# A change to a kernel

A Trainium2 kernel in Tile. Each change is traced through the code before it is run; then its result is given, and at the end why.

## The inputs

From the reference program:

~~~python
D_MODEL = 1024
BATCH = 1
SEQ = 256
DEPTH = 2
GRID_W = 64
CTX_LEN = 256
HEAD_DIM = 64
N_MIXERS = 4
GROUP_W = D_MODEL // N_MIXERS
HEADS = GROUP_W // HEAD_DIM
KV_HEADS_A = HEADS // 2
KV_HEADS_D = HEADS // 2
DIFF_DIM = HEAD_DIM // 2
WINDOW = 128
BLOCK_Q = 128
NA_ROWS = 8
NA_COLS = 16
ROPE_BASE = 10000.0
N_EXPERTS = 16
N_EXPERT_GROUPS = 4
EXPERTS_PER_GROUP = N_EXPERTS // N_EXPERT_GROUPS
TOP_K = 2
D_EXPERT = D_MODEL // 2
MOE_BLOCK = 256
ADA_CHUNKS = 6
EPS = 1e-6
NEG = -1e30
F32 = jnp.float32
COL_SIZES = (HEADS * HEAD_DIM, KV_HEADS_A * HEAD_DIM, KV_HEADS_A * HEAD_DIM,
             HEADS * HEAD_DIM, HEADS * HEAD_DIM, HEADS * HEAD_DIM,
             HEADS * 2 * DIFF_DIM, HEADS * 2 * DIFF_DIM, HEADS * HEAD_DIM,
             HEADS * HEAD_DIM, KV_HEADS_D * HEAD_DIM, KV_HEADS_D * HEAD_DIM)
D_IN = sum(COL_SIZES)
kernel_name = "hybrid_headgroup_diffusion_moe_trunk"
_drawn_inputs = setup_inputs
def setup_inputs(seed: int = 0) -> dict:
    key = jax.random.key(seed)
    ks = jax.random.split(key, 23)
    D = D_MODEL
    def nrm(k, shape, s):
        return jax.random.normal(k, shape, jnp.float32) * s
    def gain(k, shape):
        return 1.0 + 0.02 * jax.random.normal(k, shape, jnp.float32)
    return {
        "x": nrm(ks[0], (BATCH, SEQ, D), 1.0),
        "c": nrm(ks[1], (BATCH, D), 1.0),
        "ctx": nrm(ks[2], (BATCH, CTX_LEN, D), 1.0),
        "c_ctx": nrm(ks[3], (D,), 1.0),
        "ada_w": nrm(ks[4], (DEPTH, D, ADA_CHUNKS * D), 0.25 * D ** -0.5),
        "ada_b": nrm(ks[5], (DEPTH, ADA_CHUNKS * D), 0.02),
        "norm_mix_g": gain(ks[6], (DEPTH, D)),
        "norm_ffn_g": gain(ks[7], (DEPTH, D)),
        "w_in": nrm(ks[8], (DEPTH, D, D_IN), D ** -0.5),
        "qk_g_win": gain(ks[9], (DEPTH, 2, HEAD_DIM)),
        "qk_g_na": gain(ks[10], (DEPTH, 2, HEAD_DIM)),
        "qk_g_diff": gain(ks[11], (DEPTH, 2, DIFF_DIM)),
        "qk_g_gqa": gain(ks[12], (DEPTH, 2, HEAD_DIM)),
        "sink_win": nrm(ks[13], (DEPTH, HEADS), 0.5),
        "rpb_na": nrm(ks[14], (DEPTH, HEADS, 2 * NA_ROWS - 1, 2 * NA_COLS - 1), 0.1),
        "lambda_diff": nrm(ks[15], (DEPTH, 4, DIFF_DIM), 0.1),
        "out_gain": gain(ks[16], (DEPTH, D)),
        "w_out": nrm(ks[17], (DEPTH, D, D), D ** -0.5),
        "router_w": nrm(ks[18], (D, N_EXPERTS), D ** -0.5),
        "router_b": nrm(ks[19], (N_EXPERTS,), 0.01),
        "w_gate": nrm(ks[20], (DEPTH, N_EXPERTS, D, D_EXPERT), D ** -0.5),
        "w_up": nrm(ks[21], (DEPTH, N_EXPERTS, D, D_EXPERT), D ** -0.5),
        "w_down": nrm(ks[22], (DEPTH, N_EXPERTS, D_EXPERT, D), D_EXPERT ** -0.5),
    }
def setup_inputs(seed=0):
    import zlib
    import numpy as np
    out = dict(_drawn_inputs(seed))
    spreads = {}
    factors = {'norm_mix_g': 5.553,
     'norm_ffn_g': 3.436,
     'qk_g_win': 8.0,
     'qk_g_na': 8.0,
     'qk_g_diff': 8.0,
     'qk_g_gqa': 8.0,
     'sink_win': 8.0,
     'rpb_na': 6.792,
     'lambda_diff': 4.655,
     'out_gain': 8.0}
    for name, (base, spread) in spreads.items():
        noise = np.random.default_rng([zlib.crc32(name.encode()), seed]).standard_normal(out[name].shape)
        drawn = base * np.exp(spread * noise) if base else spread * noise
        out[name] = __import__('jax').numpy.asarray(drawn.astype(out[name].dtype))
    for name, factor in factors.items():
        out[name] = (out[name] * factor).astype(out[name].dtype)
    return out
~~~

## The kernel

This version passes the check below. Parts that the changes do not touch are left out, as marked.

~~~python
import math
from contextlib import ExitStack, nullcontext
import numpy as np
import concourse.bass as bass
import concourse.tile as tile
from concourse import mybir
from concourse.ap import dram_disjoint_views
from concourse.masks import make_identity
F32 = mybir.dt.float32
F32R = mybir.dt.float32r
F16 = mybir.dt.float16
BF16 = mybir.dt.bfloat16
I32 = mybir.dt.int32
AF = mybir.ActivationFunctionType
OP = mybir.AluOpType
AX = mybir.AxisListType
D = 1024
L = 2
SEQ = 256
CTX = 256
D_IN = 2560
NE = 16
FF = 512
EPS = 1e-6
NEG = -1e30
CAPS = (96, 64)
NA = 3
NC = (0, 3)
NB = ((4, 5, 7, 3, 6, 8, 2, 1, 0), (1, 3, 4, 0, 5, 2, 6, 7, 8))
PK = dict(c=(0, 16), nmg=(16, 16), og=(32, 16), rw=(48, 128), nfg=(176, 16))
PKN = 192
RW = dict(g=(0, 2 * 448), sink=(896, 8), rb=(904, 16), lam=(920, 256))
RWN = 1176
CN = dict(rope=(0, 2 * 192), bm=(384, 64))
CNN = 448
GROUPS = ("C", "B", "A", "D")
CHUNKS = dict(A=("Aq", "Akv"), B=("Bq", "Bk", "Bv"), C=("Cq", "Ck", "Cv"), D=("Dq", "Dkv"))
CH = dict(Aq=0, Akv=256, Bq=512, Bk=768, Bv=1024, Cq=1280, Ck=1536, Cv=1792, Dq=2048, Dkv=2304)
YC = dict(A=0, B=2, C=4, D=6)
def body(tc, a, dbg=None):
    nc = tc.nc
    ctx = ExitStack()
    V, S, G, PE = nc.vector, nc.scalar, nc.gpsimd, nc.tensor
    def pool(name, bufs=1, space=None, stack=None, side=None):
        kw = {} if space is None else dict(space=space)
        if side is not None:
            kw["side"] = side
        return (stack or ctx).enter_context(tc.tile_pool(name=name, bufs=bufs, reuse_waits="tile", **kw))
    const = pool("const")
    dram = pool("dram", space=bass.MemoryType.DRAM)
    small = pool("small", bufs=4)
    ring_a = pool("ring")
    t4k = pool("t4k")
    ps = pool("ps", space=bass.MemoryType.PSUM)
    def psum(tag):
        return ps.tile([128, 512], F32, name=tag, bufs=dict(mm=2, ada=1, tr=2, S=2, o=1)[tag])
    rots = dict()
    def psum_x(tag, l, n):
        if l == 0:
            return psum(tag)
        rots[tag] = rots.get(tag, 0) + 1
        return psum("ada" if rots[tag] % n == 0 else tag)
    jobs = []
    slots_free = []
    rings = {}
    state = dict(emit=0, dma=None)
    issued = []
    used = []
    def add_ring(pl, tag, order):
        rings[tag] = pl
        for i in range(len(order)):
            pl.tile([128, 2048], F32, name=f"w{tag}{i}", bufs=1)
        slots_free.extend((tag, i) for i in order)
        pump()
    def drop_ring(tag):
        assert all(x[0] != tag for x in used)
        slots_free[:] = [x for x in slots_free if x[0] != tag]
    def stream(out, in_):
        with tc.issue_after(state["dma"]) if state["dma"] is not None else nullcontext():
            state["dma"] = nc.sync.dma_start(out, in_).ins
    def pump():
        while slots_free and state["emit"] < len(jobs):
            nm, view, src = jobs[state["emit"]]
            x = slots_free[0]
            if x[0] != "a" and nm[0] not in "eo":
                xs = [y for y in slots_free if y[0] == "a"]
                if not xs:
                    break
                x = xs[0]
            slots_free.remove(x)
            t = rings[x[0]].tile([128, 2048], F32, name=f"w{x[0]}{x[1]}", bufs=1)
            tv = t.rearrange("p (k n) -> p k n", n=view)
            stream(tv, src.rearrange("(k p) n -> p k n", p=128))
            issued.append((nm, x, tv))
            state["emit"] += 1
    def next_w(nm):
        if not issued:
            pump()
        n, tag, t = issued.pop(0)
        assert n == nm, (n, nm)
        used.append(tag)
        return t
    def done_w(n=1):
        for _ in range(n):
            slots_free.append(used.pop(0))
        pump()
    ada_q = []
    def jobs_ada(n):
        for _ in range(n):
            l, cg, k = ada_q.pop(0)
            jobs.append((f"ada{l}{cg}", 2048, a["ada_w"][l, 128 * k:128 * k + 128, 2048 * cg:2048 * cg + 2048]))
    for l in range(L):
        for cg in range(3):
            ada_q.extend((l, cg, k) for k in range(8))
    ada_run = list(ada_q)
    jobs_ada(8)
    for l in range(L):
        for g in GROUPS:
            for nm in CHUNKS[g]:
                jobs.append((f"in{l}{nm}", 256, a["w_in"][l, :, CH[nm]:CH[nm] + 256]))
                if l == 0:
                    jobs_ada(4)
        for g in GROUPS:
            c0 = 128 * YC[g]
            jobs.append((f"out{l}{g}", 1024, a["w_out"][l, c0:c0 + 256]))
        for e in range(NE + 1):
            for hk in range(2):
# ... lines 128 to 133 left out
    pk = const.tile([128, PKN], F32, name="pk")
    nc.scalar.dma_start(pk, a["pk"])
    rw = const.tile([128, RWN], F32, name="rw")
    cn = const.tile([128, CNN], F32, name="cn")
    def pkv(nm):
        o, n = PK[nm]
        return pk[:, o:o + n]
    def rwv(nm):
        o, n = RW[nm]
        return rw[:, o:o + n]
    sc = const.tile([128, 8, 32], F32, name="sc")
    V.memset(sc, 0.0)
    e1 = small.tile([128, 16], F32, name="c_e", bufs=1)
# ... lines 147 to 150 left out
    X = {}
    def load_X(p, src, n, dma):
        for t in range(n):
            X[t] = p.tile([128, D], F32, name=f"x{t}")
            dma(X[t], src[128 * t:128 * t + 128])
    ident = const.tile([128, 128], F32, name="ident")
    make_identity(nc, ident)
    identr = const.tile([128, 128], F32R, name="identr")
    V.tensor_copy(identr, ident)
    iot = const.tile([128, 128], F32, name="iot")
    G.iota(iot, pattern=[[1, 128]], base=0, channel_multiplier=0, allow_small_or_imprecise_dtypes=True)
    iot1 = const.tile([128, 128], F32, name="iot1")
    G.iota(iot1, pattern=[[1, 128]], base=1, channel_multiplier=0, allow_small_or_imprecise_dtypes=True)
    pcol = const.tile([128, 1], F32, name="pcol")
    G.iota(pcol, pattern=[[1, 1]], base=0, channel_multiplier=1, allow_small_or_imprecise_dtypes=True)
    mhalf = const.tile([128, 32], F32, name="mhalf")
    V.memset(mhalf, -0.5)
    def late_consts():
        C = {}
        nc.scalar.dma_start(rw, bass.AP(tensor=a["rows"].tensor, offset=a["rows"].offset, ap=[[0, 128], [1, RWN]]))
        nc.scalar.dma_start(cn, a["cn"])
        C["upper"] = const.tile([128, 128], BF16, name="upper")
        V.tensor_scalar(C["upper"], iot, pcol, None, op0=OP.is_gt)
        C["ones_b"] = const.tile([128, 128], BF16, name="ones_b")
        V.memset(C["ones_b"], 1.0)
        C["ind2"] = const.tile([128, 2], F32, name="ind2")
# ... lines 177 to 179 left out
        C["selm"] = const.tile([8, 4, 128], F32, name="selm")
# ... lines 181 to 184 left out
        C["tri"] = const.tile([128, 2, 128], F32, name="tri")
        V.tensor_scalar(C["tri"][:, 0], iot, pcol, -NEG, op0=OP.is_gt, op1=OP.mult)
        V.tensor_scalar(C["tri"][:, 1], iot, pcol, -NEG, op0=OP.is_lt, op1=OP.mult)
        C["sel4"] = const.tile([128, 16], F32, name="sel4")
# ... lines 189 to 191 left out
        half = C["half"] = const.tile([128, 2], F32, name="half")
# ... lines 193 to 195 left out
        for nm, n, b in (("rep64", 64, 0), ("rep32", 32, 64)):
            C[nm] = const.tile([128, 128], F16, name=nm)
# ... lines 198 to 200 left out
        C["offs"] = const.tile([128, 2], F32, name="offs")
        V.memset(C["offs"][:, 0:1], 1024.0)
        V.memset(C["offs"][:, 1:2], 2048.0)
        C["tid"] = const.tile([128, 4, 2], F32, name="tid")
# ... lines 205 to 207 left out
        C["tok"] = const.tile([128, 2], F32, name="tok")
        for t in range(2):
            V.tensor_scalar(C["tok"][:, t:t + 1], pcol, 128.0 * t, None, op0=OP.add)
        C["tie"] = const.tile([128, 4, 4], F32, name="tie")
# ... lines 212 to 214 left out
        C["rwp"] = const.tile([128, 8, 32], F32, name="rwp")
        V.memset(C["rwp"], 0.0)
        V.tensor_copy(C["rwp"][:, :, 0:16], pkv("rw").rearrange("p (k e) -> p k e", e=16))
        return C
    def rsqrt(out, x, d, c=1.0):
        V.tensor_scalar(x, x, 1.0 / (d * c * c), EPS / (c * c), op0=OP.mult, op1=OP.add)
        G.tensor_tensor(out, x, mhalf[:x.shape[0], :x.shape[1]], op=OP.pow)
    modT = [const.tile([128, 2, 32], F32, name=f"modT{l}") for l in range(L)]
    amd = dram.tile([32, 512], F32, name="amd")
    acur = {}
    def ada_step(scr):
        l, cg, k = ada_run.pop(0)
        if k == 0:
            acur["p"] = psum("ada")
            ab = acur["b"] = scr.tile([128, 512], F32, name="abr")
            G.memset(ab, 0.0)
            for s in range(2):
                nc.scalar.dma_start(ab[s:128:32], a["ada_b"][l, 2048 * cg:2048 * cg + 2048].rearrange("(c n) -> c n", c=4))
        pa, ab = acur["p"], acur["b"]
        w = next_w(f"ada{l}{cg}")
        for c in range(4):
            PE.matmul(pa[32 * c:32 * c + 32], lhsT=sc[:, k], rhs=w[:, 0, 512 * c:512 * c + 512],
                      start=k == 0, stop=k == 7)
        done_w()
        if k < 7:
            return
        V.tensor_add(ab, pa, ab)
        if cg:
            for s in range(2):
                r0 = ((l * 2 + cg - 1) * 2 + s) * 4
                nc.scalar.dma_start(amd[r0:r0 + 4], ab[s:128:32])
        pt = psum("tr").rearrange("p (q n) -> p q n", n=128)
        for q in range(4):
            PE.transpose(pt[:, q], ab[:, 128 * q:128 * q + 128], ident)
        c0, c1, d0 = ((0, 4, 0), (2, 4, 16), (0, 2, 24))[cg]
        for s in range(2):
            V.tensor_copy(modT[l][:, s, d0:d0 + 4 * (c1 - c0)].rearrange("p (c q) -> p c q", q=4),
                          pt[:, :, 32 * c0 + s:32 * c1:32].rearrange("p q c -> p c q"))
    def mod_row(l, s, which):
        return ((l * 2 + (which - 2) // 2) * 2 + s) * 4 + 2 * (which % 2)
    def bcast(dst, l, s, which, dma=nc.scalar.dma_start):
        r0 = mod_row(l, s, which)
        dma(dst.rearrange("p (r n) -> p r n", r=2), amd[r0:r0 + 2].unsqueeze(0).to_broadcast([128, 2, 512]))
    ropes = const.tile([128, 2, 2, 320], F32, name="ropes")
    lamt = const.tile([128, 4], F32, name="lamt")
    GA = dict(Aq=(0, 64), Ak=(64, 64), Dq=(128, 64), Dk=(192, 64), Cq=(256, 32), Ck=(288, 32), Bq=(320, 64), Bk=(384, 64))
    def gv(l, nm):
        o, n = GA[nm]
        return rw[:, 448 * l + o:448 * l + o + n]
    def tables(l):
        for g in GROUPS:
# ... lines 266 to 277 left out
                    for h in range(2):
                        G.tensor_mul(sw(ropes[:, i, 1, o:o + n])[:, :, h], sw(sinv)[:, :, h], sw(gn)[:, :, 1 - h])
        lam_init = 0.8 - 0.6 * math.exp(-0.3 * l)
        lp = rwv("lam")[:, 128 * l:128 * l + 128].rearrange("p (a b n) -> p a b n", a=2, b=2)
        t = small.tile([128, 2, 32], F32, name="lm", bufs=1)
        V.tensor_mul(t, lp[:, :, 0], lp[:, :, 1])
        V.tensor_reduce(lamt[:, 0:2], t, axis=AX.X, op=OP.add)
        S.activation(lamt[:, 0:2], lamt[:, 0:2], AF.Exp)
        V.tensor_sub(lamt[:, 2:3], lamt[:, 0:1], lamt[:, 1:2])
        V.tensor_scalar(lamt[:, 3:4], lamt[:, 2:3], lam_init, -1.0, op0=OP.add, op1=OP.mult)
        return lam_init
    def stat(t, scr):
        ss = small.tile([128, 2], F32, name="ss")
        junk = scr.tile([128, 512], F32, name="z", bufs=2).bitcast(BF16)
        S.activation(junk, X[t], AF.Square, accum_out=ss[:, 0:1])
        rsqrt(ss[:, 1:2], ss[:, 0:1], D)
        return ss[:, 1:2]
    def make_hT(l, hTh, hTl, scr, ready):
        gs = small.tile([128, 2, 8], F32, name="gs", bufs=1)
        for s in range(2):
            xns = []
            for t in (2 * s, 2 * s + 1):
                ready(t)
                r = stat(t, scr)
                xn = scr.tile([128, D], F32, name="xn", bufs=4)
                V.tensor_scalar(xn, X[t], r, None, op0=OP.mult)
                xns.append(xn)
            V.scalar_tensor_tensor(gs[:, s], modT[l][:, s, 8:16], 1.0, pkv("nmg")[:, 8 * l:8 * l + 8],
                                   op0=OP.add, op1=OP.mult)
            o = slice(256 * s, 256 * s + 256)
            for kp in range(4):
                pt = psum("tr").rearrange("p (k t n) -> p k t n", k=2, t=2)
                f = scr.tile([128, 2, 256], F32, name="hfull", bufs=2)
                for j in range(2):
                    k = 2 * kp + j
                    for t in range(2):
                        PE.transpose(pt[:, j, t], xns[t][:, 128 * k:128 * k + 128], ident)
                for j in range(2):
                    k = 2 * kp + j
                    S.activation(f[:, j], pt[:, j].rearrange("p t n -> p (t n)"), AF.Identity,
                                 bias=modT[l][:, s, k:k + 1], scale=gs[:, s, k:k + 1])
                hh = hTh[:, 2 * kp:2 * kp + 2, o]
                V.tensor_copy(hh, f)
                (V, G)[kp % 2].tensor_sub(hTl[:, 2 * kp:2 * kp + 2, o], f, hh.bitcast(F32))
    SC = 0.125
    cnt = dict(ev=0, lo=0)
    def evac(out, in_, every=3):
        cnt["ev"] += 1
        if cnt["ev"] % every == 0:
            V.tensor_copy(out, in_)
        else:
            S.activation(out, in_, AF.Copy)
    class Mixer:
        def __init__(self, l, need_ctx, lam_init):
            self.l, self.need_ctx, self.lam_init = l, need_ctx, lam_init
            self.Vt, self.q, self.k, self.yT = {}, {}, {}, {}
            self.nq = 512 if need_ctx else 256
            self.pending = []
        def project(self, nm, tiles, done):
            w = next_w(f"in{self.l}{nm}")
            wp = []
            for q in range(4):
                x = self.ws.tile([128, 2, 2, 256], F32R, name="ws", bufs=5)
                r = w[:, 2 * q:2 * q + 2]
                S.activation(x[:, 0], r, AF.Copy)
                cnt["lo"] += 1
                (G if cnt["lo"] % 4 == 0 else V).tensor_sub(x[:, 1], r, x[:, 0].bitcast(F32))
                wp.append(x)
            done_w()
            hh, hl = self.hT
            for t in tiles:
                acc = psum("mm")[:, 0:256]
                c = slice(128 * t, 128 * t + 128)
                for k in range(8):
                    x = wp[k // 2]
                    for i, (lh, rh) in enumerate(((hh, 0), (hl, 0), (hh, 1))):
                        PE.matmul(acc, lhsT=lh[:, k, c], rhs=x[:, rh, k % 2], start=k == 0 and i == 0,
                                  stop=k == 7 and i == 2)
                self.flush()
                later = done(t, acc)
                if later is not None:
                    self.pending.append(later)
                if self.l == 0:
                    ada_step(self.ada)
        def flush(self):
            while self.pending:
                self.pending.pop(0)()
        def heads(self, nm, g, nh, d, rope, isq, v=None):
            l, stg = self.l, self.stg
            tiles = list(range(4)) if (not isq or self.need_ctx) else [0, 1]
            W = nh * d
            o = GA[g][0]
            units = nh if d == 32 or isq else 2 * nh
            nq = self.nq if isq else 512
            tag = "stq" if nq == 256 else "st"
            dst = [self.st.tile([128, 4, nq], F32R, name=tag, bufs=self.nst[tag]) for _ in range(units // 4)]
            def done(t, acc):
                u = stg.tile([128, 256], F32, name="u", bufs=6)[:, :W]
                S.activation(u, acc[:, :W], AF.Copy)
                sq = stg.tile([128, 256], F32, name="sq", bufs=2)[:, :W]
                S.activation(sq, acc[:, :W], AF.Square)
                ss = small.tile([128, 16], F32, name="hss", bufs=4)
                V.tensor_reduce(ss[:, :nh], sq.rearrange("p (h d) -> p h d", d=d), axis=AX.X, op=OP.add)
                if v is not None:
                    S.activation(v[:, t], acc[:, W:256], AF.Copy)
                r = ss[:, 8:8 + nh]
                rsqrt(r, ss[:, :nh], d, SC if isq and d == 64 else 1.0)
                u3 = u.rearrange("p (h d) -> p h d", d=d)
                if rope and t < 2:
                    t2 = stg.tile([128, 256], F32, name="sq", bufs=2)[:, :W]
                    sw = lambda ap: ap.rearrange("p h (b f x) -> p h b f x", b=2, f=2)
                    t3 = t2.rearrange("p (h d) -> p h d", d=d)
                    for h in range(2):
                        sg = (ropes[:, t, 1, o:o + d].rearrange("p (b f x) -> p b f x", b=2, f=2)[:, :, h]
                              .unsqueeze(1).to_broadcast([128, nh, 2, d // 4]))
                        V.tensor_mul(sw(t3)[:, :, :, h], sw(u3)[:, :, :, 1 - h], sg)
                    V.tensor_mul(u3, u3, ropes[:, t, 0, o:o + d].unsqueeze(1).to_broadcast([128, nh, d]))
                    V.tensor_add(u, u, t2)
                else:
                    V.tensor_mul(u3, u3, gv(l, g).unsqueeze(1).to_broadcast([128, nh, d]))
                V.scalar_tensor_tensor(u3, u3, -1.0 if isq else 1.0, r.unsqueeze(2).to_broadcast([128, nh, d]),
                                       op0=OP.mult, op1=OP.mult)
                def later():
                    nb = units // 4
                    hb = nh // nb
                    for b in range(nb):
                        uh = u3[:, hb * b:hb * b + hb]
                        sk = stg.tile([128, 4, 128], F32R, name="sk", bufs=3)
                        if d == 64 and isq:
                            x = sk.rearrange("p h (c x) -> p h c x", c=2)
                            hi, lo, ub = x[:, :, 0], x[:, :, 1], uh
                        else:
                            ub = uh.unsqueeze(2).to_broadcast([128, hb, 2, d])
                            if d == 64:
                                x = sk.rearrange("p (h c) (e x) -> p h c e x", c=2, e=2)
                                hi, lo = x[:, :, 0], x[:, :, 1]
                            elif isq:
                                x = sk.rearrange("p h (e c x) -> p h e c x", c=2, e=2)
                                hi, lo = x[:, :, :, 0], x[:, :, :, 1]
                            else:
                                x = sk.rearrange("p h (c e x) -> p h c e x", c=2, e=2)
                                hi, lo = x[:, :, 0], x[:, :, 1]
                        S.activation(hi, ub, AF.Copy)
                        V.tensor_sub(lo, ub, hi.bitcast(F32))
                        pt = psum("ada" if l else "tr").bitcast(F32R).rearrange("p (q n) -> p q n", n=128)
                        for i in range(4):
                            PE.transpose(pt[:, i], sk[:, i], identr)
                        evac(dst[b][:, :, 128 * t:128 * t + 128], pt)
                return later
            self.project(nm, tiles, done)
            return dst
        def chunks(self, key):
            d = 32 if key == "C" else 64
            nh = 8 if key == "C" else 4
            rope = key != "B"
            self.q[key] = self.heads(key + "q", key + "q", nh, d, rope, True)
            v = self.st.tile([128, 4, 256], F32, name="v", bufs=2)
            if key in "AD":
                self.k[key] = self.heads(key + "kv", key + "k", 2, 64, rope, False, v[:, :, 0:128])
            else:
                self.k[key] = self.heads(key + "k", key + "k", nh, d, rope, False)
                self.project(key + "v", range(4), lambda t, acc: S.activation(v[:, t], acc, AF.Copy) and None)
            self.flush()
            self.Vt[key] = v
        def scores(self, key, unit_q, units_k, t, k0):
            s = psum("S")
            n = len(units_k)
            for i, uk in enumerate(units_k):
                PE.matmul(s[:, k0:512], lhsT=self.q[key][unit_q // 4][:, unit_q % 4, 128 * t:128 * t + 128],
                          rhs=self.k[key][uk // 4][:, uk % 4, k0:512], start=i == 0, stop=i == n - 1)
            return s
        def put_PT(self, p, k0, PT, cols):
            n = (512 - k0) // 128
            pt = psum("tr").rearrange("p (q n) -> p q n", n=128)
            for i in range(n):
                PE.transpose(pt[:, i], p[:, k0 + 128 * i:k0 + 128 * i + 128], ident)
            evac(PT[:, 0:n, cols:cols + 128], pt[:, :n])
        def soft(self, s, t, k0, key, h, z, scale=-1.0):
            nm = small.tile([128, 4], F32, name="nm")
            lat = k0 == 0
            if key == "A" and lat:
                blk = slice(128, 256) if t == 0 else slice(0, 128)
                V.tensor_add(s[:, blk], s[:, blk], C["tri"][:, t])
            if key == "B" and lat:
                bb = self.sm.tile([128, 256], F32, name="bb", bufs=3)
                nc.scalar.dma_start(bb, a["rpbt"][self.l, :, t, h])
                b3 = bb.rearrange("p (r c) -> p r c", c=64)
                V.scalar_tensor_tensor(b3, b3, -1.0, cn[:, 384:448].unsqueeze(1).to_broadcast([128, 4, 64]),
                                       op0=OP.mult, op1=OP.add)
                V.tensor_add(s[:, 0:256], s[:, 0:256], bb)
            V.tensor_reduce(nm[:, 0:1], s[:, k0:512], axis=AX.X, op=OP.min)
            nm_ = nm[:, 0:1]
            if key == "A":
                sk = rwv("sink")[:, 4 * self.l + h:4 * self.l + h + 1]
                V.tensor_scalar(nm[:, 1:2], sk, -1.0, nm_, op0=OP.mult, op1=OP.min)
                nm_ = nm[:, 1:2]
            if scale != -1.0:
                V.tensor_scalar(nm[:, 1:2], nm_, -scale, None, op0=OP.mult)
                nm_ = nm[:, 1:2]
            p = self.sm.tile([128, 512], F32, name="p", bufs=4)
            S.activation(p[:, k0:512], s[:, k0:512], AF.Exp, bias=nm_, scale=scale, accum_out=z)
            if key == "A":
                S.activation(nm[:, 2:3], sk, AF.Exp, bias=nm_)
                V.tensor_add(z, z, nm[:, 2:3])
            return p
        def attend(self, key, st):
            l = self.l
            k0, t0 = 256 * st, 2 * st
            nkc = (512 - k0) // 128
            gqa = key in "AD"
            v = self.Vt[key]
            o = psum("o")
            Z = small.tile([128, 8], F32, name="Z", bufs=2)
            sq = self.sm.tile([128, 512], F32, name="sqo", bufs=1)
            oT = self.sm.tile([128, 512], F32, name="oT", bufs=1)
            for j in range(2):
                PTs = [self.sm.tile([128, 4, 256], F32, name="PT", bufs=self.nPT) for _ in range(2)]
                for tt in range(2):
                    for c in range(2):
# ... lines 497 to 503 left out
                        else:
                            cs = -(32 ** -0.5)
                            p = self.soft(self.scores(key, 2 * h, [2 * h], t, k0), t, k0, key, h, z, cs)
                            lr = small.tile([128, 2], F32, name="lr")
# ... lines 508 to 525 left out
            zr = small.tile([128, 8], F32, name="zr", bufs=2)
            V.reciprocal(zr, Z)
            n2 = small.tile([128, 8], F32, name="n2", bufs=2)
# ... lines 529 to 531 left out
            r = small.tile([128, 8], F32, name="go", bufs=2)
# ... lines 533 to 542 left out
            fs = small.tile([8, 128], F32, name="fs", bufs=2)
# ... lines 544 to 548 left out
            if key not in self.yT:
                self.yT[key] = t4k.tile([128, 2, 2, 256], F32, name="t4k", bufs=4)
# ... lines 551 to 555 left out
        def out_pass(self, keys, w, ts, gate, scr, eng):
            for t in ts:
                for h in range(2):
                    acc = psum("mm")
                    kk = [(key, i) for key in keys for i in range(2)]
                    for n, (key, i) in enumerate(kk):
                        PE.matmul(acc, lhsT=self.yT[key][:, t // 2, i, 128 * (t % 2):128 * (t % 2) + 128],
                                  rhs=w[key][:, i, 512 * h:512 * h + 512], start=n == 0, stop=n == len(kk) - 1)
                    z = scr.tile([128, 512], F32, name="z", bufs=2)
                    V.tensor_mul(z, acc, gate[t // 2][:, 512 * h:512 * h + 512])
                    x = X[t][:, 512 * h:512 * h + 512]
                    eng.tensor_add(x, x, z)
                yield t
    h2d = [dram.tile([512 - 256 * l, D], F32, name=f"h2d{l}") for l in range(L)]
    yd = [dram.tile([1024 - 512 * l, D], F32, name=f"yd{l}") for l in range(L)]
    x1d = dram.tile([256, D], F32, name="x1d")
    class Moe:
        def __init__(self, l, tiles, pers, scr):
            self.l, self.tiles, self.scr = l, tiles, scr
            nt = self.nt = len(tiles)
            CAP = self.CAP = CAPS[l]
            self.posm = pers.tile([128, nt, NE], F32, name="posm")
            self.mx = pers.tile([128, 2], F32, name="mx")
            self.mxi = pers.tile([1, 1], I32, name="mxi")
            self.persistent(pers)
            self.score = scr.tile([128, nt, 16], F32, name="score")
            ns = nt // 2
            self.gs = pers.tile([128, ns, 8], F32, name="gs")
            self.rwm, self.cb = [], scr.tile([128, ns, 16], F32, name="cb")
            for s in range(ns):
                V.scalar_tensor_tensor(self.gs[:, s], modT[l][:, s, 24:32], 1.0, pkv("nfg")[:, 8 * l:8 * l + 8],
                                       op0=OP.add, op1=OP.mult)
                rwm = scr.tile([128, 8, 32], F32, name=f"rwm{s}")
# ... lines 589 to 594 left out
                cc = scr.tile([16, 128], F32, name="cc")
# ... lines 596 to 599 left out
        def persistent(self, pers):
            nt, CAP = self.nt, self.CAP
            self.wts = pers.tile([128, nt, 2], F32, name="wts")
            self.idx_g = pers.tile([CAP, NE], I32, name="idxg")
            self.idx64 = pers.tile([128, NE], I32, name="idx64")
            self.idx32 = pers.tile([128, NE], I32, name="idx32") if CAP > 64 else None
            self.idv = pers.tile([128, nt, NE, 2], F16, name="idv")
# ... lines 607 to 609 left out
            nfg = scr.tile([128, D], F32, name="h2", bufs=3)
            nc.scalar.dma_start(nfg, bass.AP(tensor=a["norm_ffn_g"].tensor, offset=a["norm_ffn_g"].offset + l * D,
                                             ap=[[0, 128], [1, D]]))
            for s in range(2):
                gb = self.gb[s] = scr.tile([128, D], F32, name=f"gb{s}")
                sb = self.sb[s] = scr.tile([128, D], F32, name=f"sb{s}")
# ... lines 616 to 618 left out
        def keep(self, i, t, r):
            h2 = self.scr.tile([128, D], F32, name="h2", bufs=3)
            nc.scalar.activation(h2, X[t], AF.Copy, scale=r)
            G.tensor_tensor(h2, h2, self.gb[t // 2], op=OP.mult)
            G.tensor_tensor(h2, h2, self.sb[t // 2], op=OP.add)
            nc.scalar.dma_start(h2d[self.l][128 * i:128 * i + 128], h2)
        def token_tile(self, t):
# ... lines 626 to 628 left out
            xT = scr.tile([128, 8, 128], F32, name="h2T", bufs=1)
            for hk in range(2):
                pt = psum("tr").rearrange("p (q n) -> p q n", n=128)
                for k in range(4):
                    PE.transpose(pt[:, k], X[t][:, 512 * hk + 128 * k:512 * hk + 128 * k + 128], ident)
                evac(xT[:, 4 * hk:4 * hk + 4], pt, every=2)
            pl = psum("S")[:, 0:128]
            for j in range(2):
# ... lines 637 to 639 left out
            lg = scr.tile([128, 128], F32, name="lg", bufs=2)
# ... lines 641 to 646 left out
        def route(self):
# ... lines 648 to 653 left out
            sel = scr.tile([128, nt, 16], F32, name="sel")
            V.tensor_add(sel, score, rwv("rb").unsqueeze(1).to_broadcast([128, nt, 16]))
            def rank(src, g, nm):
                d = scr.tile([128, 512], F32, name="z", bufs=2)[:, :nt * g * 16].rearrange("p (n i j) -> p n i j", i=4, j=4)
                V.tensor_sub(d, src.unsqueeze(2).to_broadcast([128, nt * g, 4, 4]),
                             src.unsqueeze(3).to_broadcast([128, nt * g, 4, 4]))
                V.tensor_tensor(d, d, C["tie"].unsqueeze(1).to_broadcast([128, nt * g, 4, 4]), op=OP.is_gt)
                rk = scr.tile([128, nt * g, 4], F32, name="r" + nm)
                V.tensor_reduce(rk, d, axis=AX.X, op=OP.add)
                return rk
            sel4 = sel.rearrange("p t (g x) -> p (t g) x", x=4)
            rk = rank(sel4, 4, "e")
            V.scalar_tensor_tensor(sel4, rk, 2.0, sel4, op0=OP.is_lt, op1=OP.mult)
            gsc = scr.tile([128, nt * 4], F32, name="gsc")
# ... lines 668 to 671 left out
            Mb = scr.tile([128, nt, 16], BF16, name="Mb")
            M = scr.tile([128, nt, 16], F32, name="M")
            oh = scr.tile([128, 2, nt, 16], F32, name="oh")
# ... lines 675 to 684 left out
        def tables(self, oh, M, pp):
# ... lines 686 to 690 left out
            wv = scr.tile([128, 2, nt, 16], F32, name="wv")
            w2 = scr.tile([128, 2, nt], F32, name="w2")
            wsum = scr.tile([128, nt], F32, name="wsum")
            def rest():
                V.tensor_mul(wv, oh, score.unsqueeze(1).to_broadcast([128, 2, nt, 16]))
                V.tensor_reduce(w2, wv, axis=AX.X, op=OP.add)
                V.tensor_add(wsum, w2[:, 0], w2[:, 1])
                V.reciprocal(wsum, wsum)
                V.tensor_mul(self.wts.rearrange("p t k -> p k t"), w2, wsum.unsqueeze(1).to_broadcast([128, 2, nt]))
                V.tensor_reduce(self.mx[:, 0:1], pp[:, n16:n16 + 16], axis=AX.X, op=OP.max)
                V.tensor_copy(self.mxi, self.mx[0:1, 0:1])
            self.rest = rest
        def slot_batch(self, e0, n):
# ... lines 704 to 710 left out
            dd = scr.tile([128, 8], F16, name="dd", bufs=2)
# ... lines 712 to 718 left out
        def start(self):
            self.slot_batch(0, 2)
            self.gsl = []
            for i in range(2):
                gt = t4k.tile([128, D], F32, name="t4k", bufs=4)
                G.memset(gt, 0.0)
                self.gsl.append(gt)
                self.gather(gt[:self.CAP], self.idx_g[:, i:i + 1])
        def slots(self, n, pos_ap, idv_ap, p_i, scr):
            nt = self.nt
            for i in range(nt):
                o_ = scr.tile([128, 128], F16, name="ohs", bufs=4)
                V.tensor_scalar(o_[:, :n], iot1[:, :n], pos_ap(i), None, op0=OP.is_equal)
                PE.matmul(p_i, lhsT=o_[:, :n], rhs=idv_ap(i), start=i == 0, stop=i == nt - 1)
        def gather(self, gt, ix):
            G.indirect_dma_start(out=gt, out_offset=None, in_=h2d[self.l][:, :],
                                 in_offset=bass.IndirectOffsetOnAxis(ap=ix, axis=0),
                                 bounds_check=128 * self.nt - 1, oob_is_err=False)
        def scatter(self, ix, y, parts, view=None):
            yo = yd[self.l] if view is None else self.ydv[view]
            G.indirect_dma_start(out=yo.rearrange("r (h n) -> (r h) n", h=parts),
                                 out_offset=bass.IndirectOffsetOnAxis(ap=ix, axis=0),
                                 in_=y, in_offset=None, bounds_check=256 * self.nt * parts - 1, oob_is_err=False)
        def to_xT(self, gt, n):
            xT = self.p2.tile([128, 8, 128], F32, name="xT", bufs=2)[:, :, :n]
            for hk in range(2):
                pt = psum("tr").rearrange("p (q n) -> p q n", n=128)
                for k in range(4):
                    PE.transpose(pt[:, k, :n], gt[:n, 512 * hk + 128 * k:512 * hk + 128 * k + 128], ident[:n, :n])
                evac(xT[:, 4 * hk:4 * hk + 4], pt[:, :, :n], every=2)
            return xT
        def tokens(self, e):
            xT = self.to_xT(self.gsl[e % 2], self.CAP)
            if e == 0:
                self.slot_batch(2, 2)
            if e + 2 < NE:
                self.gather(self.gsl[e % 2][:self.CAP], self.idx_g[:, e + 2:e + 3])
            return xT
        def first(self, e):
            l, CAP = self.l, self.CAP
            xT = self.tokens(e)
            pa = psum("mm")
            pb = psum(("ada", "o")[e % 2]) if CAP > 64 else None
            for hk in range(2):
                w = [next_w(f"e{l}"), next_w(f"e{l}")]
# ... lines 764 to 773 left out
                done_w(2)
            return pa, pb
        def tk(self):
            t = t4k.tile([128, D], F32, name="t4k", bufs=4)
            return t[:, 0:512], t[:, 512:1024]
        def second(self, e, pa, pb):
            l, p2 = self.l, self.p2
            sg, h = self.tk()
            S.activation(sg[0:64], pa[0:64], AF.Silu)
            V.tensor_mul(h[0:64], sg[0:64], pa[64:128])
            pt = psum("tr").rearrange("p (q n) -> p q n", n=64)
            n = 4
            for k in range(4):
                PE.transpose(pt[:, k], h[0:64, 128 * k:128 * k + 128], ident[0:64, 0:64])
            if pb is not None:
                h2 = p2.tile([64, 256], F32, name="hh2", bufs=2)
                S.activation(sg[64:128, 0:256], pb[0:64, 0:256], AF.Silu)
                V.tensor_mul(h2, sg[64:128, 0:256], pb[64:128, 0:256])
                for k in range(2):
                    PE.transpose(pt[:, 4 + k], h2[:, 128 * k:128 * k + 128], ident[0:64, 0:64])
                n = 6
            hT = p2.tile([128, 8, 64], F32, name="hT", bufs=2)
            S.activation(hT[:, :n], pt[:, :n], AF.Copy)
            py = psum("S")
            py2 = psum("S") if pb is not None else None
# ... lines 799 to 814 left out
        def store(self, e, py, py2):
            p2 = self.p2
            y = p2.tile([128, 512], F32, name="y", bufs=2)
            V.tensor_copy(y, py)
            self.scatter(self.idx64[:, e:e + 1], y, 2, 2 * e)
            if py2 is not None:
                y2 = p2.tile([128, 256], F32, name="y2", bufs=2)
                S.activation(y2, py2[:, 0:256], AF.Copy)
                self.scatter(self.idx32[:, e:e + 1], y2, 4, 2 * e + 1)
        def experts(self, p2):
            self.p2 = p2
            self.start()
            p = self.first(0)
            for e in range(NE):
                if e % 4 == 0 and e + 4 < NE:
                    self.slot_batch(e + 4, 4)
                q = self.first(e + 1) if e + 1 < NE else None
                self.second(e, *p)
                p = q
        def overflow(self):
# ... lines 835 to 837 left out
            with tc.If(v > CAP):
                ecol = p2.tile([128, 1], F32, name="ecol")
                V.memset(ecol, 0.0)
                with tc.For_i(0, NE, 1) as ei:
                    eq = p2.tile([128, 16], F32, name="eq")
                    V.tensor_scalar(eq, iot[:, 0:16], ecol, None, op0=OP.is_equal)
                    V.tensor_scalar(ecol, ecol, 1.0, None, op0=OP.add)
                    pe_ = p2.tile([128, nt, 16], F32, name="pe_")
                    eqb = eq.unsqueeze(1).to_broadcast([128, nt, 16])
                    V.tensor_mul(pe_, self.posm, eqb)
                    pos = p2.tile([128, nt], F32, name="pos")
                    V.tensor_reduce(pos, pe_, axis=AX.X, op=OP.add)
                    idc = p2.tile([128, nt, 2], F16, name="idc")
                    for k in range(2):
                        V.tensor_mul(pe_, self.idv[:, :, :, k], eqb)
                        idf = p2.tile([128, nt], F32, name="idf")
                        V.tensor_reduce(idf, pe_, axis=AX.X, op=OP.add)
                        V.tensor_copy(idc[:, :, k], idf)
                    for b in range(-(-(128 * nt - CAP) // 128)):
                        posb = p2.tile([128, nt], F32, name="posb")
# ... lines 858 to 860 left out
                        ix = p2.tile([128, 2], I32, name="ix")
# ... lines 862 to 865 left out
        def general(self, ei, xT):
            l, p2 = self.l, self.p2
            pgs = []
            for nm in ("w_gate", "w_up"):
                pg = psum("mm")
                for k in range(8):
                    wk = p2.tile([128, 1, 512], F32, name="wk" if l < L - 1 else "y", bufs=2)
                    nc.sync.dma_start(wk, a[nm][l, bass.ds(ei, 1), 128 * k:128 * k + 128].rearrange("e p n -> p e n"))
                    PE.matmul(pg, lhsT=xT[:, k], rhs=wk[:, 0], start=k == 0, stop=k == 7)
                pgs.append(pg)
            sg, h = self.tk()
            S.activation(sg, pgs[0], AF.Silu)
            V.tensor_mul(h, sg, pgs[1])
            pt = psum("tr").rearrange("p (q n) -> p q n", n=128)
            for k in range(4):
                PE.transpose(pt[:, k], h[:, 128 * k:128 * k + 128], ident)
            hT = p2.tile([128, 4, 128], F32, name="hT", bufs=2)
            S.activation(hT, pt, AF.Copy)
            y = p2.tile([128, D], F32, name="yo" if l < L - 1 else "ys", bufs=1 if l < L - 1 else 2)
            for hf in range(2):
                py = psum("S")
                for f in range(4):
                    wk = p2.tile([128, 1, 512], F32, name="wk" if l < L - 1 else "y", bufs=2)
# ... lines 889 to 891 left out
                V.tensor_copy(y[:, 512 * hf:512 * hf + 512], py)
            return y
        def combine(self, t, g5, scr):
            yy = scr.tile([128, 2, D], F32, name="yy", bufs=3)
            nc.sync.dma_start(yy, yd[self.l][256 * t:256 * t + 256].rearrange("(p k) n -> p k n", k=2))
            S.activation(yy[:, 0], yy[:, 0], AF.Copy, scale=self.wts[:, t, 0:1])
            V.scalar_tensor_tensor(yy[:, 0], yy[:, 1], self.wts[:, t, 1:2], yy[:, 0], op0=OP.mult, op1=OP.add)
            G.tensor_tensor(yy[:, 0], yy[:, 0], g5[t // 2], op=OP.mult)
            V.tensor_add(X[t], X[t], yy[:, 0])
            if t < 2:
                nc.scalar.dma_start(x1d[128 * t:128 * t + 128], X[t])
    class MoeOnChip(Moe):
        def persistent(self, pers):
            self.tw = pers.tile([128, self.nt, NE, 2], F32, name="tw")
            self.h2s = {}
        def keep(self, i, t, r):
            self.h2s[i] = t4k.tile([128, D], F32, name="t4k", bufs=4)
            S.activation(self.h2s[i], X[t], AF.Copy, scale=r)
        def modulated(self, xT, px, d):
            sc, sh = self.gs[:, 0, d:d + 1], modT[self.l][:, 0, 16 + d:17 + d]
            if d % 2:
                V.tensor_scalar(xT, px, sc, sh, op0=OP.mult, op1=OP.add)
            else:
                S.activation(xT, px, AF.Identity, bias=sh, scale=sc)
        def tables(self, oh, M, pp):
            nt, scr, tw = self.nt, self.scr, self.tw
            n16 = 16 * nt
            ms = scr.tile([128, nt, 16], F32, name="ms")
            wsum = scr.tile([128, nt], F32, name="wsum")
            for t in range(nt):
                G.tensor_scalar(tw[:, t, :, 0], iot[:, 0:16], 0.0, C["tok"][:, t:t + 1], op0=OP.mult, op1=OP.add)
            def rest():
                V.tensor_mul(ms, M, self.score)
                V.tensor_reduce(wsum, ms, axis=AX.X, op=OP.add)
                V.reciprocal(wsum, wsum)
                V.tensor_mul(tw[:, :, :, 1], ms, wsum.unsqueeze(2).to_broadcast([128, nt, 16]))
                V.tensor_reduce(self.mx[:, 0:1], pp[:, n16:n16 + 16], axis=AX.X, op=OP.max)
                V.tensor_copy(self.mxi, self.mx[0:1, 0:1])
            self.rest = rest
        def batch(self, e0, n):
            p2, nt = self.p2, self.nt
            OH = []
            for t in range(nt):
                o = p2.tile([128, n, 2, 64], F32, name=f"OH{t}", bufs=2)
# ... lines 936 to 939 left out
            xT = p2.tile([128, 8, 64 * n], F32, name="xTb", bufs=3)
            for dp in range(4):
                px = psum("tr").rearrange("p (d n) -> p d n", d=2)[:, :, :64 * n]
                for j in range(2):
                    d = 2 * dp + j
# ... lines 945 to 954 left out
            sw = p2.tile([128, n, 3], F32, name="sw", bufs=4)
# ... lines 956 to 959 left out
        def tokens(self, e):
            return self.ready[e][0]
        def store(self, e, py, py2):
            p2, nt = self.p2, self.nt
            sw = self.ready[e][1]
            oT = p2.tile([128, nt, 128], F32R, name="oTb", bufs=2)
            for t in range(nt):
                V.tensor_scalar(oT[:, t], iot, sw[:, 2 * t:2 * t + 1], None, op0=OP.is_equal)
            y = p2.tile([128, 512], F32, name="y", bufs=2)
            ys = p2.tile([128, 2, 512], F32R, name="ys", bufs=2)
# ... lines 970 to 974 left out
            def add():
                for t in range(nt):
                    for c in range(2):
                        PE.matmul(self.acc[t, c], lhsT=oT[:, t], rhs=ys[:, c], start=False, stop=e == NE - 1)
            self.todo.append(add)
        def experts(self, p2):
# ... lines 981 to 984 left out
            self.batch(2, 2)
            tags = ["ada", "o", "S", "tr"]
            self.acc = {(t, c): psum(tags[2 * t + c]) for t in range(2) for c in range(2)}
            for (t, c), acc in self.acc.items():
                PE.matmul(acc, lhsT=ident, rhs=X[t][:, 512 * c:512 * c + 512], start=True, stop=False)
            for e in range(NE):
                q = self.first(e + 1) if e + 1 < NE else None
# ... lines 992 to 999 left out
        def finish(self):
            for t in range(self.nt):
                for c in range(2):
                    h = slice(512 * c, 512 * c + 512)
                    if c:
                        V.tensor_copy(X[t][:, h], self.acc[t, c])
                    else:
                        S.activation(X[t][:, h], self.acc[t, c], AF.Copy)
            self.overflow()
            for t in range(self.nt):
                (nc.sync, nc.scalar)[t].dma_start(a["out"][128 * t:128 * t + 128], X[t])
        def overflow(self):
# ... lines 1012 to 1014 left out
            with tc.If(v > CAP):
                ecol = p2.tile([128, 1], F32, name="ecol")
                V.memset(ecol, 0.0)
                with tc.For_i(0, NE, 1) as ei:
                    eq = p2.tile([128, 16], F32, name="eq")
# ... lines 1020 to 1022 left out
                    pe_ = p2.tile([128, nt, 16], F32, name="pe_")
                    pos = p2.tile([128, nt, 2], F32, name="pos")
# ... lines 1025 to 1027 left out
                    for b in range(-(-(128 * nt - CAP) // 128)):
                        posb = p2.tile([128, nt], F32, name="posb")
                        V.tensor_scalar(posb, pos[:, :, 0], -float(CAP + 128 * b), None, op0=OP.add)
                        OH = []
                        for t in range(nt):
                            o = p2.tile([128, 2, 2, 64], F32, name=f"OH{t}", bufs=2).rearrange("p e c x -> p (e c x)")[:, 0:128]
                            V.tensor_scalar(o, iot1, posb[:, t:t + 1], None, op0=OP.is_equal)
                            OH.append(o)
                        xT = p2.tile([128, 8, 128], F32, name="xTb", bufs=3)
                        for d in range(8):
                            px = psum("mm")[:, 0:128]
                            for t in range(nt):
                                PE.matmul(px, lhsT=self.h2s[t][:, 128 * d:128 * d + 128], rhs=OH[t],
# ... lines 1041 to 1043 left out
                        for t in range(nt):
                            V.tensor_scalar(OH[t], OH[t], pos[:, t, 1:2], None, op0=OP.mult)
                            pt = psum("mm")[:, 0:128]
                            PE.transpose(pt, OH[t], ident)
                            ot = p2.tile([128, nt, 128], F32, name="oTb", bufs=2)[:, 0]
                            V.tensor_copy(ot, pt)
                            for c in range(2):
                                h = slice(512 * c, 512 * c + 512)
                                pz = psum("mm")
                                PE.matmul(pz, lhsT=ot, rhs=y[:, h], start=True, stop=True)
                                z = p2.tile([128, 512], F32, name="y", bufs=2)
                                g = p2.tile([128, 512], F32, name="y", bufs=2)
# ... lines 1056 to 1062 left out
    C = {}
    for l in range(L):
        need_ctx = l < L - 1
        tiles = list(range(4)) if need_ctx else [0, 1]
        P, Q = sides[l], sides[1 - l]
        stP, stQ = ExitStack(), ExitStack()
        ap_ = pool(f"ada{l}", stack=stP, side=P)
        hp = pool(f"hT{l}", stack=stP, side=P)
        hT = [hp.tile([128, 8, 512], F32R, name=f"hT{i}") for i in range(2)]
# ... lines 1072 to 1086 left out
        m = Mixer(l, need_ctx, lam_init)
        m.hT, m.ada = hT, ap_
        m.ws, m.stg = ws, stg
        m.st = pool(f"st{l}", stack=stQ, side=Q)
        m.sm = pool(f"sm{l}", stack=stQ, side=Q)
        m.nst = dict(st=5) if need_ctx else dict(st=3, stq=4)
        m.nPT = 3
        for g in GROUPS[:-1]:
# ... lines 1095 to 1108 left out
        for s in range(len(tiles) // 2):
            gate[s] = scr.tile([128, D], F32, name=f"gate{s}")
# ... lines 1111 to 1132 left out
        if l < L - 1:
            for s in range(len(tiles) // 2):
                g5[s] = p2.tile([128, D], F32, name=f"g5{s}")
                bcast(g5[s], l, s, 5)
        else:
            moe.gate = p2.tile([128, 512], F32, name="gh")
# ... lines 1139 to 1155 left out
def _rope_tables():
    p = np.arange(256)
    row, col = (p // 64).astype(np.float32), (p % 64).astype(np.float32)
    def table(h):
        half = h // 2
        inv = (np.float32(10000.0) ** (-np.arange(half, dtype=np.float32) / np.float32(half))).astype(np.float32)
        cs, sn = [], []
        for pos in (row, col):
            ang = (pos[:, None] * inv).astype(np.float32).astype(np.float64)
            c, s = np.cos(ang), np.sin(ang)
            cs += [c, c]
            sn += [-s, s]
        return np.concatenate(cs + sn, axis=1).astype(np.float32)
    t64, t32 = table(32), table(16)
    return np.concatenate([t64, t32], axis=1)
def _constants():
    cn = np.zeros((128, CNN), np.float32)
    r = _rope_tables()
    cn[:, 0:192], cn[:, 192:384] = r[:128], r[128:]
    qc = np.arange(128) % 64
    cs = np.clip(qc - 8, 0, 48)
    kc = np.arange(64)
    ok = (kc[None] >= cs[:, None]) & (kc[None] < cs[:, None] + 16)
    cn[:, 384:448] = np.where(ok, 0.0, 1e30)
    return cn
def _layout(i):
    g = {k: np.asarray(v) for k, v in i.items()}
# ... lines 1183 to 1185 left out
    def put(nm, v):
        pk[:, PK[nm][0]:PK[nm][0] + v.shape[1]] = v
# ... lines 1188 to 1217 left out
    for nm in ("ada_w", "ada_b", "w_in", "w_gate", "w_up", "w_down", "norm_ffn_g"):
        o[nm] = g[nm]
    return {k: np.ascontiguousarray(v) for k, v in o.items()}
def _perm():
    idx = []
    for c in range(8):
        base = (c // 2) * 256
        j = c % 2
        for p in range(128):
            hh, d = p // 64, p % 64
            h = 2 * hh + j if c // 2 in (0, 3) else 2 * j + hh
            idx.append(base + 64 * h + d)
    return np.array(idx)
_NAMES = ["xc", "pk", "rows", "cn", "rpbt", "ada_w", "ada_b", "w_in", "w_out", "norm_ffn_g", "w_gate", "w_up", "w_down"]
def kernel(**inputs):
# ... lines 1233 to 1238 left out
    for name in _NAMES:
        arr = lay[name]
        arrays[f"in_{name}_dram"] = arr
        args[name] = nc.dram_tensor(f"in_{name}_dram", arr.shape, mybir.dt.from_np(arr.dtype), kind="ExternalInput").ap()
    args["out"] = nc.dram_tensor("out_0_dram", (SEQ, D), F32, kind="ExternalOutput").ap()
    with _tile.TileContext(nc) as tc:
        body(tc, args)
    r = _run(nc, [arrays], core_ids=[0])
    return r.results[0]["out_0_dram"].reshape(1, SEQ, D)
~~~

## The check

Each version is built for the chip and then run in the instruction-level simulator with its race detector on. The run must end, and the outputs must be finite and agree with the reference within bounds. A version can fail by a data race, a semaphore race, a deadlock, NaN or inf, wrong values, a read of memory that it has not written, or a refusal by the build. The simulator fills memory that was never written with NaN and refuses most reads of bytes that still belong to an earlier tile. Tile gives a tile its slot at its first write; tiles of one tag take their slots in the order in which the code first writes them, while other ready work may be reordered; a deadlock over slots is found when the kernel is built.

## Change 1, to the kernel above

~~~diff
--- before.py
+++ after.py
@@ -53,7 +53,7 @@
     t4k = pool("t4k")
     ps = pool("ps", space=bass.MemoryType.PSUM)
     def psum(tag):
-        return ps.tile([128, 512], F32, name=tag, bufs=dict(mm=2, ada=1, tr=2, S=2, o=1)[tag])
+        return ps.tile([128, 512], F32, name=tag, bufs=dict(mm=2, ada=1, tr=1, tk=1, S=2, o=1)[tag])
     rots = dict()
     def psum_x(tag, l, n):
         if l == 0:
@@ -419,7 +419,7 @@
                                 hi, lo = x[:, :, 0], x[:, :, 1]
                         S.activation(hi, ub, AF.Copy)
                         V.tensor_sub(lo, ub, hi.bitcast(F32))
-                        pt = psum("ada" if l else "tr").bitcast(F32R).rearrange("p (q n) -> p q n", n=128)
+                        pt = psum_x("tk", l, 2).bitcast(F32R).rearrange("p (q n) -> p q n", n=128)
                         for i in range(4):
                             PE.transpose(pt[:, i], sk[:, i], identr)
                         evac(dst[b][:, :, 128 * t:128 * t + 128], pt)
~~~

### Trace

1. Hunk 1 alters `psum`: tag `tr` goes from two slots to one, and a new tag `tk` gets one. Each tile is `[128, 512]` F32, which is 2 KiB per partition, one bank. Hunk 2 alters the transpose target of `later()` inside `heads`: formerly `tr` in layer 0 and `ada` in layer 1, now `psum_x("tk", l, 2)`. No shape, index or explicit semaphore changes.

2. Is there room? Before: mm 2 + ada 1 + tr 2 + S 2 + o 1 = 8 banks. After: mm 2 + ada 1 + tr 1 + tk 1 + S 2 + o 1 = 8 banks. PSUM has 8 banks per partition, so the total still fits exactly.

3. What does `psum_x("tk", l, 2)` return? For l = 0, `if l == 0: return psum(tag)` gives `tk`. For l = 1, `rots["tk"]` counts 1, 2, 3, ...; odd counts give `tk`, even counts give `ada`. Both names are keys of the dict. The `bitcast(F32R)` and rearrange act on the same `[128, 512]` shape as before, and `identr` and `sk` remain F32R.

4. Could an `ada` tile in layer 1 meet an open modulation accumulator? The queue holds 2 × 3 × 8 = 48 steps. Jobs are queued as 8 up front plus 4 for each of the 10 layer-0 chunks, 48 in all. `project` calls `ada_step` under `if self.l == 0`, once per tile, with 4 tiles per chunk: 40 steps. The other 8 must run in unprinted lines, ahead of the layer-0 chunks by stream order. By layer 1 the accumulator `acur["p"]` is finished, so the bank is free for rotation.

5. Does a layer-0 user hold one `tr` tile while writing another? `ada_step` fills `pt` with four transposes and copies it out. `make_hT` takes one `pt` per kp, and `S.activation` reads it before the next. `put_PT`, `to_xT` and `token_tile` take one, fill it, and `evac` it. `Moe.second` reads its `pt` into `hT`. Each tile is drained by code preceding the next request, so one slot only serialises these.

6. Does anything hold `tr` for long? In `MoeOnChip.experts`: `tags = ["ada", "o", "S", "tr"]`, then `self.acc = {(t, c): psum(tags[2 * t + c]) ...}`. So `acc[1, 1]` is a `tr` tile. Its first write is `PE.matmul(acc, lhsT=ident, ..., start=True, stop=False)`, before the expert loop, and that takes the slot.

7. When is it released? A release depends on every accessor. The accessors are the seeding matmul, the matmuls of `add()` with `stop=e == NE - 1` for e from 0 to 15, and the read in `finish`, `V.tensor_copy(X[t][:, h], self.acc[t, c])` for t = 1, c = 1. The slot is thus held from before e = 0 until after e = 15. In the old version the second `tr` slot served all transposes meanwhile; now none is left.

8. Does the expert work need another `tr` tile in that span? `MoeOnChip` does not override `second`, whose printed text has `pt = psum("tr").rearrange("p (q n) -> p q n", n=64)` followed by four transposes of `h` into `pt`, then `S.activation(hT[:, :n], pt[:, :n], AF.Copy)`. The loop's calls are partly left out, but `second` is the printed producer of `h` and `hT` from the `pa` that `first` returns, ahead of the down projection and `store`. `batch` also takes `px = psum("tr")`; its calls inside the loop are unseen.

9. Follow e = 0. The first transpose into `pt` waits for the release of `acc[1, 1]`. That release waits for `finish`'s copy, which waits for the `add()` matmuls. Those need `ys`, produced from `py`, which needs `hT`, which needs `pt`. The chain closes on itself. Reordering ready work does not help, because first writes within one tag keep code order: `acc[1, 1]` first, `pt` after it.

10. Do the other held tags explain why the old version ran? `S` has two slots, one for `acc[1, 0]`, one for `py`; with CAPS[1] = 64, `pb` is None, so `py2` and the `ada`/`o` tiles of `first` are not needed. Only `tr` loses its spare.

11. Finding: layer 1's expert phase requests a `tr` bank while the sole one is pinned by an output accumulator. The cycle is independent of schedule and data, and slot cycles are detected when the kernel is built, ahead of any value or race. The forecast is a deadlock; the rotation of `tk` and `ada` shows no fault of its own.

Verdict before the run: it deadlocks (chance of passing: 3 in 100).

### Result

The version deadlocked.

~~~text
DeadlockException: Deadlock detected!
Tile oTb_10625 (needed by I-10626, InstTensorScalarPtr from kernel.py::967) is waiting for a slot of tag 'oTb' (without tag= or offset=, a tile's tag is its name) of pool 'moee1' (bufs=2); all of that tag's slots are held by oTb_10460, oTb_10522.
Tile OH0_10722 (needed by I-10723, InstTensorTensor from kernel.py::936) is waiting for a slot of tag 'OH0' (without tag= or offset=, a tile's tag is its name) of pool 'moee1' (bufs=2); all of that tag's slots are held by OH0_10396, OH0_10557.
Tile OH1_10724 (needed by I-10725, InstTensorTensor from kernel.py::936) is waiting for a slot of tag 'OH1' (without tag= or offset=, a tile's tag is its name) of pool 'moee1' (bufs=2); all of that tag's slots are held by OH1_10398, OH1_10559.
Tile tr_10401 (needed by I-10402, InstMatmult from kernel.py::946) is waiting for a slot of tag 'tr' (without tag= or offset=, a tile's tag is its name) of pool 'ps' (bufs=1); all of that tag's slots are held by tr_10366.
Tile t4k_10602 (needed by I-10603, InstActivation from kernel.py::782) is waiting for a slot of tag 't4k' (without tag= or offset=, a tile's tag is its name) of pool 't4k' (bufs=4); all of that tag's slots are held by t4k_10153, t4k_10200, t4k_10437, t4k_10499.
Tile wb6_10452 (needed by I-10453, InstDMACopy from kernel.py::80) is waiting for a slot of tag 'wb6' (without tag= or offset=, a tile's tag is its name) of pool 'ringb1' (bufs=1); all of that tag's slots are held by wb6_10056.
If the tiles on a line above must be live at the same time, raise bufs= for their tag or give some of them another tag.
  line 1244, in kernel: with _tile.TileContext(nc) as tc:
~~~

## Trying a fix

Steps 6 to 9 found it. `tr_10401`, needed at line 946, waits for the only `tr` slot (bufs=1), held by `tr_10366`, likely `acc[1, 1]`. Line 946 is likely in `batch`, ahead of the transposes in `second`. The accumulator must move to `tk`, which is idle there.

~~~diff
--- before.py
+++ after.py
@@ -984,5 +984,5 @@
             p = self.first(0)
             self.batch(2, 2)
-            tags = ["ada", "o", "S", "tr"]
+            tags = ["ada", "o", "S", "tk"]
             self.acc = {(t, c): psum(tags[2 * t + c]) for t in range(2) for c in range(2)}
             for (t, c), acc in self.acc.items():
~~~

`acc[1, 1]` now pins `tk`, whose printed users end with the mixer, and the one `tr` slot is left for `batch` and `second`, as many as before the change. The total stays at 8 banks. The remaining risk is a left-out line that holds two `tr` tiles at once; the message shows none, and the held accumulator is the only printed long-lived `tr` tile, so a pass is expected. Chance of passing: 93 in 100.

The patched version passed the check.

The run confirms that moving `acc[1, 1]` to `tk` cures the cycle; it was simulated, not run on a chip. The rotation of `tk` and `ada` in layer 1 stays and passed together with the new tags, but no run tested it alone. The one `tr` slot of the change stays as well, in both layers. That line 946 lies in `batch` follows from the marks, since lines 945 to 954 are left out inside it; only its place ahead of `second` rests on the left-out lines of the loop. No other printed place needs mending.

## Why change 1 failed

The deciding rule is Tile's: a slot is freed only after its tile's last accessor, and tiles of one tag take slots in code order. An accumulator read only in `finish` therefore keeps its slot through the expert loop. Before the change, the second `tr` slot protected these lines: one held the accumulator, the other served `px` and the transposes of `second`.

On a chip. The build stops while the instructions are being ordered, so no program exists and nothing reaches a chip.

The trace in hindsight. The forecast was right. Steps 6 and 7 decided it. Step 9 holds, since `pt` does wait for that release, but it does not name the tile that the message reports: line 946 lies in `batch`, whose only printed `tr` tile is `px`, and `second`'s `pt` is very likely behind it. Step 8 had noted `px` but not followed it, its loop calls being unseen.

Step 4 relied on left-out lines for the other 8 modulation steps, and step 9 on the left-out making of `ys`. The sums hold: 48 jobs, 40 printed steps, 8 banks. The deadlock left the `tk`/`ada` rotation of step 3 untested; the patched version keeps it and passes.

To carry over. When a PSUM tag's slot count is lowered, list every tile of that tag that stays live across a loop, including tiles named through a list of tags, and check that at least one slot remains for the short-lived users inside the loop. They can share that slot in turn where none holds one tile while it needs another.
